# A change to a kernel

A Trainium2 kernel in raw Bass. Each change is traced through the code before it is run; then its result is given, and at the end why.

## The inputs

From the reference program:

~~~python
D_MODEL = 1024
BATCH = 1
SEQ = 256
DEPTH = 2
N_A_LAYERS = DEPTH // 2
N_B_LAYERS = DEPTH - N_A_LAYERS
N_EVEN = (DEPTH + 1) // 2
N_ODD = DEPTH // 2
CONV_WIDTH = 31
N_HEADS = 16
HEAD_DIM = D_MODEL // N_HEADS
DILATED_GROUPS = ((128, 1), (512, 4), (2048, 16))
N_GROUPS = len(DILATED_GROUPS)
Q_WIDTH = N_GROUPS * N_HEADS * HEAD_DIM
BLK = 128
N_BUCKETS = 32
MAX_DISTANCE = 2048
D_FF = 2752
N_EXPERTS = 8
TOP_K = 2
D_FF_EXPERT = 3584
EPS = 1e-6
NEG = -1e30
kernel_name = "yoco_conformer_dilated_moe_trunk"
_drawn_inputs = setup_inputs
def setup_inputs(seed: int = 0) -> dict:
    key = jax.random.key(seed)
    ks = jax.random.split(key, 32)
    def nrm(k, shape, scale):
        return jax.random.normal(k, shape, jnp.float32) * scale
    def gain(k, shape):
        return 1.0 + 0.02 * jax.random.normal(k, shape, jnp.float32)
    D = D_MODEL
    return {
        "x": nrm(ks[0], (BATCH, SEQ, D), 1.0),
        "rel_bias": nrm(ks[1], (N_BUCKETS, N_GROUPS * N_HEADS), 0.5),
        "conv_norm": gain(ks[2], (N_A_LAYERS, D)),
        "conv_w_in": nrm(ks[3], (N_A_LAYERS, D, 2 * D), D ** -0.5),
        "conv_b_in": nrm(ks[4], (N_A_LAYERS, 2 * D), 0.02),
        "conv_dw_w": nrm(ks[5], (N_A_LAYERS, CONV_WIDTH, D), CONV_WIDTH ** -0.5),
        "conv_dw_b": nrm(ks[6], (N_A_LAYERS, D), 0.02),
        "conv_ln_g": gain(ks[7], (N_A_LAYERS, D)),
        "conv_ln_b": nrm(ks[8], (N_A_LAYERS, D), 0.02),
        "conv_w_out": nrm(ks[9], (N_A_LAYERS, D, D), D ** -0.5),
        "conv_b_out": nrm(ks[10], (N_A_LAYERS, D), 0.02),
        "kv_norm": gain(ks[11], (D,)),
        "w_kv": nrm(ks[12], (D, 2 * Q_WIDTH), D ** -0.5),
        "k_norm": gain(ks[13], (N_GROUPS, HEAD_DIM)),
        "attn_norm": gain(ks[14], (N_B_LAYERS, D)),
        "w_q": nrm(ks[15], (N_B_LAYERS, D, Q_WIDTH), D ** -0.5),
        "q_norm": gain(ks[16], (N_B_LAYERS, N_GROUPS, HEAD_DIM)),
        "w_o": nrm(ks[17], (N_B_LAYERS, N_HEADS * HEAD_DIM, D), (N_HEADS * HEAD_DIM) ** -0.5),
        "ffn_norm": gain(ks[18], (DEPTH, D)),
        "ffn_w_gate": nrm(ks[19], (N_EVEN, D, D_FF), D ** -0.5),
        "ffn_w_up": nrm(ks[20], (N_EVEN, D, D_FF), D ** -0.5),
        "ffn_w_down": nrm(ks[21], (N_EVEN, D_FF, D), D_FF ** -0.5),
        "moe_router": nrm(ks[22], (N_ODD, D, N_EXPERTS), D ** -0.5),
        "moe_w_gate": nrm(ks[23], (N_ODD, N_EXPERTS, D, D_FF_EXPERT), D ** -0.5),
        "moe_w_up": nrm(ks[24], (N_ODD, N_EXPERTS, D, D_FF_EXPERT), D ** -0.5),
        "moe_w_down": nrm(ks[25], (N_ODD, N_EXPERTS, D_FF_EXPERT, D), D_FF_EXPERT ** -0.5),
    }
def setup_inputs(seed=0):
    import zlib
    import numpy as np
    out = dict(_drawn_inputs(seed))
    spreads = {}
    factors = {'kv_norm': 3.489, 'k_norm': 5.801, 'attn_norm': 4.078, 'q_norm': 4.17}
    for name, (base, spread) in spreads.items():
        noise = np.random.default_rng([zlib.crc32(name.encode()), seed]).standard_normal(out[name].shape)
        drawn = base * np.exp(spread * noise) if base else spread * noise
        out[name] = __import__('jax').numpy.asarray(drawn.astype(out[name].dtype))
    for name, factor in factors.items():
        out[name] = (out[name] * factor).astype(out[name].dtype)
    return out
~~~

## The kernel

This version passes the check below. Parts that the changes do not touch are left out, as marked.

~~~python
from contextlib import ExitStack
import math
import numpy as np
import concourse.bass as bass
from concourse import mybir
P = 128
D = 1024
SEQ = 256
NB = SEQ // P
KC = D // P
CONV = 31
HEADS = 16
DH = 64
GROUPS = ((128, 1), (512, 4), (2048, 16))
NG = len(GROUPS)
# ... lines 16 to 21 left out
FF_KC = -(-FF // P)
# ... lines 23 to 27 left out
EPS = 1e-6
NEG = -1e30
CONV_DVE = 5
DIAGS = 8
RING = 4
# ... lines 33 to 35 left out
S_WIN = 0
S_WOUT = S_WIN + 8
S_FFN = S_WOUT + 4
S_DOWN = S_FFN + 4 * FF_CHUNKS
S_KVQ = S_DOWN + FF_KC // 2
S_WO = S_KVQ + 2 * 18
# ... lines 42 to 47 left out
    before = np.triu(np.ones((P, P), np.float32), 1)
# ... lines 49 to 66 left out
def build(nc, a, out):
# ... lines 68 to 71 left out
    with ExitStack() as ctx:
        def sb(name, shape, dt=f32, where=ctx):
            return where.enter_context(nc.sbuf_tensor("sb_" + name, shape, dt))
        def sem(name):
            return ctx.enter_context(nc.semaphore(name))
        raw = sb("raw", [P, RING, SLAB])
        w_hi = sb("w_hi", [P, RING, SLAB], f32r)
        w_lo = sb("w_lo", [P, RING, SLAB], f32r)
        x = sb("x", [P, NB, D])
        xt_hi = sb("xt_hi", [P, KC, SEQ], f32r)
        xt_lo = sb("xt_lo", [P, KC, SEQ], f32r)
# ... lines 83 to 88 stand in the diff
        def phase():
            return ExitStack()
        with phase() as ph:
            z = sb("z", [P, NB, D], where=ph)
# ... lines 93 to 106 stand in the diff
            mask_sb = sb("mask_sb", [HEADS, NG, BW], where=ph)
            bias_sb = sb("bias_sb", [HEADS, NG, BW], where=ph)
        with phase() as ph:
            z_b = sb("z_b", [P, NB, D], where=ph)
            silu_ff = sb("silu_ff", [P, NB, FF_COLS], where=ph)
# ... lines 112 to 114 left out
        with phase() as ph:
            z_c = sb("z_c", [P, NB, D], where=ph)
# ... lines 117 to 127 left out
        with phase() as ph:
            h_tok = sb("h_tok", [P, NB, D], where=ph)
            h_t = sb("h_t", [P, KC, SEQ], where=ph)
            gain_row = sb("gain_row", [P, D], where=ph)
# ... lines 132 to 143 left out
            before = sb("before", [P, P], where=ph)
# ... lines 145 to 159 left out
        acc = ctx.enter_context(nc.psum_tensor("acc", [P, 4, 512], f32))
        tb = ctx.enter_context(nc.psum_tensor("tb", [P, 4, 512], f32))
        raw_in = [sem(f"raw_in{s}") for s in range(RING)]
        hi_done = [sem(f"hi_done{s}") for s in range(RING)]
        lo_done = [sem(f"lo_done{s}") for s in range(RING)]
# ... lines 165 to 170 stand in the diff
        sq_done, ms_done, sd_done, z_done = sem("sq_done"), sem("ms_done"), sem("sd_done"), sem("z_done")
        xt_tr, xt_hi_done, xt_lo_done = sem("xt_tr"), sem("xt_hi_done"), sem("xt_lo_done")
        act_step, dve_step, pool_step = sem("act_step"), sem("dve_step"), sem("pool_step")
        pad_done = sem("pad_done")
        glu_sig, glu_u, glu_tr, glu_t = sem("glu_sig"), sem("glu_u"), sem("glu_tr"), sem("glu_t")
        diag_a, diag_p, diag_used, conv_mm, conv_out = (sem(n) for n in ("diag_a", "diag_p", "diag_used", "conv_mm", "conv_out"))
        conv_done, conv_tr, var_done, lnsd_done = sem("conv_done"), sem("conv_tr"), sem("var_done"), sem("lnsd_done")
        res_done = sem("res_done")
        ff_silu, ff_act = sem("ff_silu"), sem("ff_act")
        fft_tr, fft_hi, fft_lo = sem("fft_tr"), sem("fft_hi"), sem("fft_lo")
        pr_sq, pr_ms, pr_sd, pr_kn, pr_tr, pr_t = (sem(n) for n in
            ("pr_sq", "pr_ms", "pr_sd", "pr_kn", "pr_tr", "pr_t"))
        bias_t_in = [sem("bias_t_in0"), sem("bias_t_in1")]
        at_qk, at_add, at_max, at_exp, at_norm, at_tr, at_ta, at_pv, at_o = (sem(n) for n in
            ("at_qk", "at_add", "at_max", "at_exp", "at_norm", "at_tr", "at_ta", "at_pv", "at_o"))
        rt_mm, rt_v, rt_e, rt_rank_in, rt_rank, rt_counts, rt_done = (sem(n) for n in
            ("rt_mm", "rt_v", "rt_e", "rt_rank_in", "rt_rank", "rt_counts", "rt_done"))
        ht_done = sem("ht_done")
        pick_done, put_done, rk_sem, sh_sem = sem("pick_done"), sem("put_done"), sem("rank_taken"), sem("share_taken")
        gather_mm, xs_hi_done, xs_lo_done = sem("gather_mm"), sem("xs_hi_done"), sem("xs_lo_done")
        e_silu, e_act = sem("e_silu"), sem("e_act")
        et_tr, et_hi, et_lo = sem("et_tr"), sem("et_hi"), sem("et_lo")
        put_tr, put_t_done = sem("put_tr"), sem("put_t_done")
        y_done, sc_mm, sum_done = sem("y_done"), sem("sc_mm"), sem("sum_done")
        out_done = sem("out_done")
        C_DWB, C_CN, C_LG, C_LB, C_KVN, C_AN, C_F0 = range(CONV, CONV + 7)
        NCOL = CONV + 7
        def wait_slab(eng, i):
            eng.wait_ge(slab_used[i % RING], i // RING + 1)
# ... lines 200 to 222 left out
        def fixed_slabs():
# ... lines 224 to 235 left out
            for d in range(FF_KC // 2):
                yield (w_src(a["ffn_w_down"][0], 2 * d, 2, 0, D) if d < FF_KC // 2 - 1 else None), 2, D
            for half in range(2):
                for w, c0 in ((a["w_q"][0], 0), (a["w_kv"], 0), (a["w_kv"], QW)):
                    for g in range(NG):
                        for kh in range(2):
                            yield w_src(w, 4 * kh, 4, c0 + g * D + 512 * half, 512), 4, 512
            for c in range(2):
                for kh in range(2):
                    yield w_src(a["w_o"][0], 4 * kh, 4, 512 * c, 512), 4, 512
        JOB_COUNT = 15
        def job_loops(eng, body):
            per_pair = 2 * JOB_SLABS // RING
            with eng.Fori(0, NE // 2) as i:
                job = Job(i * 2, 0, [i * per_pair + BASE[s] for s in range(RING)])
# ... lines 251 to 253 left out
            n_over = eng.value_load(job_list[0:1, JOB_COUNT:JOB_COUNT + 1], min_val=0, max_val=3)
            done = [BASE[s] + NE // 2 * per_pair for s in range(RING)]
            slabs = [sum(FIRST_JOB.slot(q) == s for q in range(JOB_SLABS)) for s in range(RING)]
            with eng.If(n_over > 0):
# ... lines 258 to 263 stand in the diff
            if isinstance(use, int):
                extra = 16 if (s == i % RING and use >= i // RING) else 0
                return 16 * (use + 1) + extra
            return use * 16 + (16 + (16 if s == i % RING else 0))
        @block.sync
        def _(sp):
            sp.dma_start(x[:, :, :], a["x"][0].rearrange("(b p) d -> p b d", p=P)).then_inc(x_in, 16)
            rows = [(a["conv_dw_b"], C_DWB), (a["conv_norm"], C_CN), (a["conv_ln_g"], C_LG), (a["conv_ln_b"], C_LB),
                    (a["kv_norm"].rearrange("(o d) -> o d", o=1), C_KVN), (a["attn_norm"], C_AN), (a["ffn_norm"][0:1], C_F0)]
# ... lines 273 to 277 left out
            def load(i):
                s, use = i % RING, i // RING
                src, k, n = slabs[i]
                if use:
                    sp.wait_ge(lo_done[s], use)
                if src is None:
                    w = a["ffn_w_down"][0]
                    k0 = FF_KC - 2
                    sp.dma_start(raw[:, s, 0:D], w[k0 * P:(k0 + 1) * P, :]).then_inc(raw_in[s], 16)
                    sp.dma_start(raw[0:FF_TAIL, s, D:2 * D], w[(k0 + 1) * P:FF, :]).then_inc(raw_in[s], 16)
                else:
                    sp.dma_start(slab_view(raw, s, k, n), src).then_inc(raw_in[s], 16)
            for i in range(RING):
                load(i)
            sp.dma_start(bout_row[0:1, :], a["conv_b_out"]).then_inc(bout_in, 16)
            sp.dma_start(rel_sb[:, :], a["rel_bias"]).then_inc(tables_in, 16)
            sp.dma_start(hot_sb[:, :, :], a["c_hot"]).then_inc(tables_in, 16)
            sp.dma_start(mask_sb[:, :, :], a["c_mask"]).then_inc(tables_in, 16)
            for i in range(4, S_FFN):
                load(i)
            sp.wait_ge(bias_rows, 1)
            sp.dma_start(scratch_bias.rearrange("c h g w -> h c (g w)"),
                         bias_sb[:, :, :].rearrange("h g w -> h (g w)").unsqueeze(1).to_broadcast([HEADS, COPIES, NG * BW])).then_inc(bias_out, 16)
            for i in range(S_FFN, S_KVQ + 18):
                load(i)
# ... lines 303 to 310 left out
            sp.wait_ge(res_done, 5 + 0)
            load_bias(0)
            load_bias(1)
            first = S_KVQ + 18
            for i in range(first, first + RING):
# ... lines 316 to 324 stand in the diff
            for i in range(S_WO, S_END):
                load(i)
            def load_expert_slab(s, use, src, k, n):
                sp.wait_ge(lo_done[s], use)
# ... lines 329 to 331 left out
            def gate_up_slab(job, expert, q, c):
                w = a[("moe_w_gate", "moe_w_up")[q // 2]][0, bass.ds(expert, 1)].rearrange("o k n -> (o k) n")
                kh = q % 2
                load_expert_slab(*job.gate_up(q, c), w[kh * 512:(kh + 1) * 512, bass.ds(c * 512, 512)].rearrange("(k p) n -> p k n", p=P), 4, 512)
# ... lines 336 to 356 left out
        E_CONV_IN, E_CONV_OUT, E_FFN, E_QKV, _, _, _, E_O = range(8)
        nu = HEADS
        @block.tensor
        def _(pe):
# ... lines 361 to 367 left out
            def slab_mm(i, k0, k, n, first, last, outs, xh=xt_hi, xl=xt_lo, rows=None):
                s, use = i % RING, i // RING
                pe.wait_ge(lo_done[s], use + 1)
                wh, wl = slab_view(w_hi, s, k, n), slab_view(w_lo, s, k, n)
                for kk in range(k):
                    r = slice(0, P if rows is None else rows[kk])
                    for tok, col, o in outs:
                        ins = three(o, xh[r, k0 + kk, tok], xl[r, k0 + kk, tok], wh[r, kk, col], wl[r, kk, col],
                                    first and kk == 0, last and kk == k - 1)
                ins.then_inc(slab_used[s], 1)
                return ins
            def blocks(bank, n):
                return [(slice(P * b, P * b + P), slice(0, n), acc[:, bank + b, 0:n]) for b in range(NB)]
            def to_xt(event, src):
                if event:
                    pe.wait_ge(xt_lo_done, 4 * event)
                pe.wait_ge(z_done, event + 1)
# ... lines 385 to 387 left out
                            k = 2 * pair + kk
                            ins = transpose(tb[:, pair, kk * SEQ + b * P:kk * SEQ + b * P + P], src[:, b, k * P:k * P + P])
                    ins.then_inc(xt_tr, 1)
            def bin_products(c, half):
# ... lines 392 to 397 stand in the diff
            bin_products(0, 0)
            pe.wait_ge(consts_in, 16)
            pe.wait_ge(rows_in, 16 * 8)
            pe.wait_ge(heads_in, 16 * 4)
            for k in range(KC):
                transpose(acc[:, 2, k * 40:k * 40 + NCOL], vec_rows[0:NCOL, k * P:k * P + P])
            transpose(acc[:, 3, 0:2 * NG], kq_rows[0:2 * NG, :]).then_inc(cols_tr, 1)
# ... lines 405 to 407 left out
            bin_products(0, 1)
            for c in range(2):
                for half in range(2):
                    for kh in range(2):
                        if c == 0 and half == 0:
                            pe.wait_ge(xt_lo_done, 4 * E_CONV_IN + 2 * kh + 2)
# ... lines 414 to 420 stand in the diff
                        for b in range(NB):
                            k = 4 * c + 2 * pair + kk
# ... lines 423 to 429 stand in the diff
                ins = nc.tensor.matmul(acc[:, k - CONV_DVE, 0:SEQ], diag[:, n % DIAGS, :], u_t[:, k, t:t + SEQ],
                                       start=t == 0, stop=t == CONV - 1)
                ins.then_inc(diag_used, 1)
                if t == CONV - 1:
# ... lines 434 to 441 left out
            pe.wait_ge(tables_in, 48)
            for g in range(NG):
                ins = nc.tensor.matmul(acc[0:HEADS, g, 0:BW], rel_sb[:, g * HEADS:(g + 1) * HEADS], hot_sb[:, g, :],
                                       start=True, stop=True)
# ... lines 446 to 464 stand in the diff
                i = S_FFN + 4 * c
                if c:
                    pe.wait_ge(ff_silu, c)
                for kh in range(2):
                    if c == 0:
                        pe.wait_ge(xt_lo_done, 4 * E_FFN + 2 * kh + 2)
                    slab_mm(i + kh, 4 * kh, 4, FF_COLS, kh == 0, kh == 1, blocks(0, FF_COLS))
                if c:
                    pe.wait_ge(ff_act, c)
                for kh in range(2):
                    slab_mm(i + 2 + kh, 4 * kh, 4, FF_COLS, kh == 0, kh == 1, blocks(2, FF_COLS))
# ... lines 476 to 495 left out
            pe.wait_ge(res_done, 4)
# ... lines 497 to 506 left out
            def project(half):
                for m in range(9):
                    mm = 9 * half + m
                    event = E_QKV + 2 * half + (m == 3)
# ... lines 511 to 519 left out
                    for kh in range(2):
                        if m in (0, 3):
                            pe.wait_ge(xt_lo_done, 4 * event + 2 * kh + 2)
# ... lines 523 to 545 left out
            def pv(head):
# ... lines 547 to 552 left out
                for g in range(NG):
                    v = slice(g * 512 + h * DH, g * 512 + h * DH + DH)
# ... lines 555 to 557 left out
            for half in range(2):
# ... lines 559 to 561 left out
                n0 = nu * half
                pe.wait_ge(pr_sq, 9 * (half + 1))
                qk(n0)
                qk(n0 + 1)
                for n in range(n0, n0 + nu):
                    if n + 2 < n0 + nu:
                        qk(n + 2)
                    if n > n0:
                        probs_transposes(n - 1)
                    if n % 2 and n - n0 >= 3:
                        pv((n - 3) // 2)
# ... lines 573 to 579 stand in the diff
                for kk in range(2):
                    for b in range(NB):
                        k = 2 * pair + kk
                        ins = transpose(tb[:, pair, kk * SEQ + b * P:kk * SEQ + b * P + P], h_tok[:, b, k * P:k * P + P])
            ins.then_inc(xt_tr, 1)
            pe.wait_ge(ht_done, 1)
            for b in range(NB):
                for k in range(KC):
                    ins = nc.tensor.matmul(acc[:, b, 0:NE], h_t[:, k, b * P:b * P + P], router[:, k, :],
# ... lines 589 to 591 left out
            nc.tensor.matmul(acc[:, 2, 0:NE], before[:, :], chosen[:, 0, :], start=True, stop=True)
            nc.tensor.matmul(acc[:, 2, 8:8 + NE], ones[:, :], chosen[:, 0, :], start=True, stop=False, skip_group_check=True)
            nc.tensor.matmul(acc[:, 2, 8:8 + NE], before[:, :], chosen[:, 1, :], start=False, stop=True, skip_group_check=True)
            nc.tensor.matmul(acc[:, 3, 0:NE], ones[:, :], chosen[:, 0, :], start=True, stop=False)
            nc.tensor.matmul(acc[:, 3, 0:NE], ones[:, :], chosen[:, 1, :], start=False, stop=True).then_inc(rt_rank, 1)
# ... lines 597 to 626 left out
            def job_products(job, further=False):
                j = job.j
                col = slice(0, 512)
# ... lines 630 to 661 left out
        def _(act):
            state = {"split": 0, "step": 0}
            def step(ins):
                ins.then_inc(act_step, 1)
                state["step"] += 1
            def settle():
                act.wait_ge(act_step, state["step"])
            def split_slot(s, use):
# ... lines 670 to 672 left out
                nc.scalar.copy(w_hi[:, s, :], raw[:, s, :]).then_inc(hi_done[s], 1)
            def split_to(n):
                while state["split"] < min(n, S_END):
                    i = state["split"]
                    split_slot(i % RING, i // RING)
                    state["split"] += 1
            def to_xt(event, fn, per_bank=1):
                for pair in range(4):
                    act.wait_ge(xt_tr, 4 * event + pair + 1)
                    for kk in range(2):
                        k = 2 * pair + kk
                        ins = fn(k, tb[:, pair, kk * SEQ:(kk + 1) * SEQ])
                    ins.then_inc(xt_hi_done, 1)
            def gain_fn(col):
                return lambda k, t: nc.scalar.activation(xt_hi[:, k, :], t, ACT.Copy, scale=cols[:, k, col:col + 1])
# ... lines 688 to 696 stand in the diff
            act.dma_start(bin_row[0:1, :], a["conv_b_in"]).then_inc(bias_in, 16)
            for half in range(2):
                act.dma_start(kq_rows[0:NG, DH * half:DH * half + DH], a["k_norm"]).then_inc(heads_in, 16)
                act.dma_start(kq_rows[NG:2 * NG, DH * half:DH * half + DH], a["q_norm"][0]).then_inc(heads_in, 16)
            act.sem_inc(e_silu, 1)
            def conv_chunk_out(k):
                act.wait_ge(conv_mm, k - CONV_DVE + 1)
                nc.scalar.activation(conv_t[:, k, :], acc[:, k - CONV_DVE, 0:SEQ], ACT.Identity,
# ... lines 705 to 709 left out
            act.wait_ge(cols_tr, 1)
            nc.scalar.copy(cols[:, :, 0:NCOL], acc[:, 2, 0:KC * 40].rearrange("p (k c) -> p k c", k=KC)[:, :, 0:NCOL]).then_inc(cols_done, 1)
            act.wait_ge(cols_done, 1)
            act.wait_ge(gains_done, 1)
# ... lines 714 to 719 stand in the diff
                    act.wait_ge(diag_used, n - DIAGS + 1)
                nc.scalar.activation(diag[:, n % DIAGS, :], ident[:, :], ACT.Copy, scale=cols[:, k, t:t + 1]).then_inc(diag_a, 1)
            for c in range(2):
                if c:
                    for n in range(0, DIAGS, 2):
                        diag_out(n)
                split_to(4 * c + 7)
                wait_slab(act, S_WIN + 4 * c + 3)
                nc.scalar.activation(sig[:, :, :], acc[:, 2:4, :], ACT.Sigmoid).then_inc(glu_sig, 1)
                for pair in range(2):
                    act.wait_ge(glu_tr, 2 * c + pair + 1)
                    k = 4 * c + 2 * pair
                    nc.scalar.copy(u_t[:, k:k + 2, CONV - 1:], tb[:, 2 * c + pair, :].rearrange("p (k t) -> p k t", k=2)).then_inc(glu_t, 1)
                if c == 0:
                    split_to(8)
            for n, (k, t) in enumerate(PE_TAPS):
                if n % 2 == 0 and n >= DIAGS:
# ... lines 737 to 747 stand in the diff
                    k = 2 * pair + kk
                    step(nc.scalar.activation(act_tmp[:, k, :], tb[:, pair, kk * SEQ:(kk + 1) * SEQ], ACT.Silu,
                                              scale=cols[:, k, C_LG:C_LG + 1], bias=cols[:, k, C_LB:C_LB + 1]))
# ... lines 751 to 757 stand in the diff
            split_to(S_FFN + 4)
            for c in range(FF_CHUNKS):
                wait_slab(act, S_FFN + 4 * c + 1)
                if c:
                    act.wait_ge(ff_act, c)
                nc.scalar.activation(silu_ff[:, :, :], acc[:, 0:2, 0:FF_COLS], ACT.Silu).then_inc(ff_silu, 1)
                split_to(S_FFN + 4 * c + 8)
            n_down = FF_KC // 2
            for d in range(n_down):
                act.wait_ge(fft_tr, d + 1)
                if d < n_down - 1:
                    nc.scalar.copy(actt_hi[:, 2 * d:2 * d + 2, :], tb[:, d % 4, :].rearrange("p (k t) -> p k t", k=2)).then_inc(fft_hi, 1)
                else:
                    nc.scalar.copy(actt_hi[:, 2 * d, :], tb[:, d % 4, 0:SEQ])
                    nc.scalar.copy(actt_hi[0:FF_TAIL, 2 * d + 1, :], tb[0:FF_TAIL, d % 4, SEQ:2 * SEQ]).then_inc(fft_hi, 1)
                if d >= 3:
# ... lines 774 to 780 stand in the diff
            split_to(S_KVQ + 4)
            def heads_out(half, m):
                n = 6 * half + m
                g = m % 3
                dst, gain = (q_t, qk_gain[:, NG + g:NG + g + 1]) if m < 3 else (k_t, qk_gain[:, g:g + 1])
                act.wait_ge(pr_tr, n + 1)
                for i in range(2):
                    k0 = 4 * g + 2 * i
                    ins = nc.scalar.activation(dst[:, k0:k0 + 2, :], tb[:, 2 * (n % 2) + i, :].rearrange("p (k t) -> p k t", k=2),
                                               ACT.Copy, scale=gain)
                ins.then_inc(pr_t, 1)
            def project(half):
                for m in range(9):
# ... lines 794 to 796 left out
                    split_to(min(S_KVQ + 2 * mm + 4, S_KVQ + 18 * (half + 1)))
                    wait_slab(act, S_KVQ + 2 * mm + 1)
                    bank = 2 * (mm % 2)
                    if m >= 6:
                        nc.scalar.copy(v_tok[:, :, (m - 6) * 512:(m - 5) * 512], acc[:, bank:bank + 2, :]).then_inc(pr_sq, 1)
# ... lines 802 to 807 left out
                    nc.scalar.activation(sq[:, :, :], acc[:, bank:bank + 2, :], ACT.Square).then_inc(pr_sq, 1)
# ... lines 809 to 812 left out
            def probs_out(n):
# ... lines 814 to 818 left out
                nc.scalar.copy(probs_t[:, head % 2, :, b * P:b * P + nk],
                               tb[:, 0:2, :].rearrange("p i n -> p (i n)")[:, 0:NG * nk].rearrange("p (g k) -> p g k", g=NG)).then_inc(at_ta, 1)
            def o_out(pair):
                act.wait_ge(at_pv, 2 * pair + 2)
                nc.scalar.copy(o_t[:, pair, :], tb[:, 2 + pair % 2, 0:SEQ]).then_inc(at_o, 1)
            for half in range(2):
                project(half)
                n0 = nu * half
                for n in range(n0, n0 + nu):
# ... lines 828 to 830 left out
                        act.wait_ge(at_tr, n - 1)
                    nc.scalar.activation(probs[n % 2][:, 0:NG * nk], scores[:, n % 2, 0:NG * nk], ACT.Exp,
                                         bias=small[:, 20 + n % 2:21 + n % 2], accum_out=small[:, 24 + n % 4:25 + n % 4]).then_inc(at_exp, 1)
                    if n > n0:
# ... lines 835 to 853 stand in the diff
            act.wait_ge(xt_tr, 4 * E_O + 1)
            for i in range(4):
                ins = nc.scalar.copy(h_t[:, 2 * i:2 * i + 2, :], tb[:, i, :].rearrange("p (k t) -> p k t", k=2))
            ins.then_inc(ht_done, 1)
# ... lines 858 to 860 left out
            def gather_out(job):
                act.wait_ge(gather_mm, job + 1)
                nc.scalar.copy(xs_hi[:, :, :], tb[:, 0:2, :].rearrange("p i (k t) -> p (i k) t", t=P)).then_inc(xs_hi_done, 1)
            gather_out(0)
            def act_out(jc, kc):
                act.wait_ge(et_tr, jc + 1)
                nc.scalar.copy(aet_hi[:, kc, :], tb[:, 2, :].rearrange("p (k t) -> p k t", k=4)).then_inc(et_hi, 1)
            def job_rounding(job, further=False):
                j = job.j
                def chunk(c, first):
                    jc = j * FE_CHUNKS + c
                    for q in range(2 if first else 0, 4):
# ... lines 873 to 875 left out
                    nc.scalar.activation(silu_e[:, :], acc[:, 0, :], ACT.Silu).then_inc(e_silu, 1)
# ... lines 877 to 881 left out
                for d in range(FE_KC // 2):
                    split_slot(*job.down(d))
                    if d == 3:
# ... lines 885 to 887 left out
                        nc.scalar.copy(put_t[:, :, :], tb[:, 3, 0:SEQ].rearrange("p (b t) -> p b t", b=NB)).then_inc(put_t_done, 1)
# ... lines 889 to 893 left out
        def _(pool):
            pool.wait_ge(consts_in, 16)
            pool.wait_ge(cols_done, 1)
            for n, (k, t) in enumerate(PE_TAPS):
                if n % 2:
                    if n >= DIAGS:
                        pool.wait_ge(diag_used, n - DIAGS + 1)
                    nc.gpsimd.tensor_scalar(diag[:, n % DIAGS, :], ident[:, :], cols[:, k, t:t + 1], None, ALU.mult).then_inc(diag_p, 1)
            G = nc.gpsimd
            state = {"step": 0}
            def step(ins):
                ins.then_inc(pool_step, 1)
                state["step"] += 1
                pool.wait_ge(pool_step, state["step"])
# ... lines 908 to 917 left out
            for k in range(3):
# ... lines 919 to 923 left out
                for b in range(NB):
# ... lines 925 to 927 left out
                    step(G.tensor_tensor(over[:, 6, :], mine, over[:, 6, :], ALU.mult))
# ... lines 929 to 931 left out
            step(G.tensor_copy(job_list[:, NE:NE + 3], small[:, 40:43]))
            G.tensor_copy(job_list[:, JOB_COUNT:JOB_COUNT + 1], upto[:, NE - 1:NE]).then_inc(rt_done, 1)
        @block.vector
        def _(dve):
            V = nc.vector
            state = {"split": 0, "step": 0}
            def step(ins):
                ins.then_inc(dve_step, 1)
                state["step"] += 1
            def settle():
                dve.wait_ge(dve_step, state["step"])
            def split_slot(s, use):
                dve.wait_ge(hi_done[s], use + 1)
                V.tensor_tensor(w_lo[:, s, :], raw[:, s, :], w_hi[:, s, :].bitcast(f32), ALU.subtract).then_inc(lo_done[s], 1)
            def split_to(n):
                while state["split"] < min(n, S_END):
# ... lines 948 to 959 stand in the diff
            def to_xt(event, fn):
                for pair in range(4):
                    dve.wait_ge(xt_hi_done, 4 * event + pair + 1)
                    for kk in range(2):
# ... lines 964 to 966 left out
            def gain_fn(col):
                return lambda k, t: V.scalar_tensor_tensor(xt_lo[:, k, :], t, cols[:, k, col:col + 1],
                                                           xt_hi[:, k, :].bitcast(f32), ALU.mult, ALU.subtract)
            for s0 in (e_act, et_lo, sum_done):
                dve.sem_inc(s0, 1)
            V.memset(small[:, 33:34], 1.0).then_inc(pad_done, 1)
            V.memset(ones_row[0:1, :], 1.0).then_inc(pad_done, 1)
            V.memset(u_t[:, :, 0:CONV - 1], 0.0).then_inc(pad_done, 1)
            norm(0, z).then_inc(z_done, 1)
            dve.wait_ge(cols_tr, 1)
            V.tensor_scalar(qk_gain[:, 0:NG], acc[:, 3, 0:NG], 1.0, None, ALU.mult)
            V.tensor_scalar(qk_gain[:, NG:2 * NG], acc[:, 3, NG:2 * NG], DH ** -0.5, None, ALU.mult).then_inc(gains_done, 1)
            dve.wait_ge(cols_done, 1)
            split_to(1)
            to_xt(E_CONV_IN, gain_fn(C_CN))
            split_to(4)
            def glu(c):
                dve.wait_ge(glu_sig, c + 1)
                V.tensor_tensor(u_tok[:, :, c * 512:c * 512 + 512], acc[:, 0:2, :], sig[:, :, :], ALU.mult).then_inc(glu_u, 1)
            def conv(*chunks, glu_at=None):
                n0, n = CONV * chunks[0], len(chunks)
                for t in range(CONV):
                    if t == glu_at:
                        glu(1)
                    for i, k in enumerate(chunks):
                        if t == 0:
                            ins = V.tensor_scalar(conv_t[:, k, :], u_t[:, k, 0:SEQ], cols[:, k, 0:1], cols[:, k, C_DWB:C_DWB + 1], ALU.mult, ALU.add)
                        else:
# ... lines 995 to 1000 stand in the diff
            dve.wait_ge(glu_t, 1)
# ... lines 1002 to 1007 stand in the diff
                for i in range(2):
                    step(V.bn_stats(bn[:, b, i, :], tb[:, 2 * b + i, :]))
            settle()
            for b in range(NB):
                step(V.bn_aggr(small[:, 12 + 2 * b:14 + 2 * b], bn[:, b, :, :].rearrange("p i s -> p (i s)")))
            settle()
            var = small[:, 12:16].rearrange("p (b i) -> p b i", b=NB)[:, :, 1]
            V.tensor_scalar(ms, var, EPS, None, ALU.add).then_inc(var_done, 1)
            dve.wait_ge(lnsd_done, 1)
            step(V.reciprocal(rr, sd))
            settle()
            for b in range(NB):
                ins = V.tensor_scalar(z[:, b, :], tb[:, 2 * b:2 * b + 2, :].rearrange("p i n -> p (i n)"),
                                      small[:, 12 + 2 * b:13 + 2 * b], rr[:, b:b + 1], ALU.subtract, ALU.mult)
            ins.then_inc(z_done, 1)
            dve.wait_ge(bias_mm, 1)
            V.tensor_tensor(bias_sb[:, :, :], acc[0:HEADS, 0:NG, 0:BW], mask_sb[:, :, :], ALU.add).then_inc(bias_rows, 1)
            to_xt(E_CONV_OUT, lambda k, t: V.tensor_tensor(xt_lo[:, k, :], act_tmp[:, k, :], xt_hi[:, k, :].bitcast(f32), ALU.subtract))
            split_to(S_WOUT + 4)
            def residual(last_slabs):
                for c, i in enumerate(last_slabs):
                    wait_slab(dve, i)
                    V.tensor_tensor(x[:, :, c * 512:c * 512 + 512], x[:, :, c * 512:c * 512 + 512], acc[:, 2 * c:2 * c + 2, :], ALU.add).then_inc(res_done, 1)
            residual((S_WOUT + 1, S_WOUT + 3))
            dve.wait_ge(res_done, 2)
            norm(1, z_b).then_inc(z_done, 1)
# ... lines 1034 to 1037 left out
            for c in range(FF_CHUNKS):
# ... lines 1039 to 1041 left out
                V.tensor_tensor(act_ff[:, :, c * FF_COLS:(c + 1) * FF_COLS], acc[:, 2:4, 0:FF_COLS], silu_ff[:, :, :], ALU.mult).then_inc(ff_act, 1)
# ... lines 1043 to 1054 left out
            dve.wait_ge(res_done, 4)
            norm(2, z_c).then_inc(z_done, 4)
            V.engine_nop().then_inc(res_done, 1)
# ... lines 1058 to 1060 left out
            def project(half):
                for m in range(9):
# ... lines 1063 to 1069 left out
                    bank = 2 * (mm % 2)
# ... lines 1071 to 1073 left out
                    V.tensor_scalar(ms16[:, :, 0:8], ss16[:, :, 0:8], 1.0 / DH, EPS, ALU.mult, ALU.add).then_inc(pr_ms, 1)
# ... lines 1075 to 1083 left out
            def soft(n):
# ... lines 1085 to 1092 left out
                ps = acc[:, 2 * (n % 2):2 * (n % 2) + 2, :].rearrange("p i (g k) -> p (i g) k", g=2)[:, 0:NG, 0:nk]
                V.tensor_tensor(sc, ps, bias_t[:, h % 2, :, SEQ - nk:SEQ], ALU.add).then_inc(at_add, 1)
                dve.wait_ge(at_add, n + 1)
                V.reduce_max(small[:, 20 + n % 2:21 + n % 2], scores[:, n % 2, 0:NG * nk], AX.X, negate=True).then_inc(at_max, 1)
            def normalise(n):
                nk = P * (n % 2 + 1)
                r = small[:, 28 + n % 4:29 + n % 4]
                dve.wait_ge(at_exp, n + 1)
                step(V.reciprocal(r, small[:, 24 + n % 4:25 + n % 4]))
                settle()
                p = probs[n % 2][:, 0:NG * nk]
                V.tensor_scalar(p, p, r, None, ALU.mult).then_inc(at_norm, 1)
            for half in range(2):
                project(half)
                n0 = nu * half
                soft(n0)
                for n in range(n0, n0 + nu):
# ... lines 1110 to 1129 stand in the diff
            step(V.memset(rank[:, :, NE:], 1000.0))
            for q in range(2):
                split_slot(*FIRST_JOB.gate_up(q, 0))
            dve.wait_ge(rt_mm, 1)
            step(V.tensor_copy(logits[:, :, :], acc[:, 0:2, 0:NE]))
            settle()
            for b in range(NB):
                step(V.max(top[:, b, :], logits[:, b, :]))
            settle()
            for b in range(NB):
                step(V.max_index(top_i[:, b, :], top[:, b, :], logits[:, b, :]))
            settle()
            step(V.tensor_copy(top_f[:, :, :], top_i[:, :, :]))
            V.tensor_tensor(gate2[:, :, 0], top[:, :, 1], top[:, :, 0], ALU.subtract).then_inc(rt_v, 1)
            settle()
# ... lines 1145 to 1147 left out
            settle()
            V.tensor_tensor(chosen[:, :, :], hot1[:, :, :], hot2[:, :, :], ALU.add).then_inc(rt_rank_in, 1)
# ... lines 1150 to 1166 left out
            V.tensor_copy(over[:, 7, :], acc[:, 3, 0:NE]).then_inc(rt_counts, 1)
# ... lines 1168 to 1174 left out
            def gather_out(job):
                dve.wait_ge(xs_hi_done, job + 1)
                V.tensor_tensor(xs_lo[:, :, :], tb[:, 0:2, :].rearrange("p i (k t) -> p (i k) t", t=P), xs_hi[:, :, :].bitcast(f32), ALU.subtract).then_inc(xs_lo_done, 1)
            pick_of(0, 0)
            gather_out(0)
            def e_mult(job, c):
# ... lines 1181 to 1184 left out
                V.tensor_tensor(act_e[:, :], acc[:, 1, :], silu_e[:, :], ALU.mult).then_inc(e_act, 1)
            def act_out(jc, kc):
                dve.wait_ge(et_hi, jc)
                V.tensor_tensor(aet_lo[:, kc, :], tb[:, 2, :].rearrange("p (k t) -> p k t", k=4), aet_hi[:, kc, :].bitcast(f32), ALU.subtract).then_inc(et_lo, 1)
            def take_y(job):
                for s in (1, 3):
                    dve.wait_ge(slab_used[s], job.use[s])
                V.tensor_copy(y_e[:, :], acc[:, 2:4, :].rearrange("p i n -> p (i n)")).then_inc(y_done, 1)
            def add_sum(j):
                dve.wait_ge(sc_mm, j + 1)
                V.tensor_tensor(x[:, :, :].rearrange("p b d -> p (b d)"), x[:, :, :].rearrange("p b d -> p (b d)"),
                                tb[:, :, :].rearrange("p i n -> p (i n)"), ALU.add).then_inc(sum_done, 1)
# ... lines 1197 to 1252 left out
~~~

## The check

Each version is built for the chip and then run in the instruction-level simulator with its race detector on. The run must end, and the outputs must be finite and agree with the reference within bounds. A version can fail by a data race, a semaphore race, a deadlock, NaN or inf, wrong values, a read of memory that it has not written, or a refusal by the build. The simulator fills memory that was never written with NaN and refuses most reads of bytes that still belong to an earlier tile. The race detector takes semaphore waits and drains, with what follows from them, as order. Queue order serves between TensorE's matmuls and transposes, except in the row-tile case below; on another engine it does not order a compute instruction's write after an earlier compute instruction's read, whatever the distance. It also counts as data races, when nothing orders them, two engines on one PSUM bank and 32-partition quadrant, reads included; two matmuls from different row tiles of one tiling mode into one bank and quadrant; and two Pool instructions in which different Q7 cores both read or both write the same 16 partitions, the cores being counted from each operand's start partition. A wait on an engine's compute instruction covers its earlier compute instructions. Most reads of SBUF or PSUM bytes last written under another tensor's name are refused, padding included.

## Change 1, to the kernel above

~~~diff
--- before.py
+++ after.py
@@ -83,6 +83,7 @@
         ident = sb("ident", [P, P])
         small = sb("small", [P, 64])
         ss, ms, sd, rr = (small[:, 2 * i:2 * i + 2] for i in range(4))
+        ss_c = [small[:, 34:36], small[:, 36:38]]
         cols = sb("cols", [P, KC, 40])
         qk_gain = sb("qk_gain", [P, 8])
         ss16, ms16, sd16, rr16 = (sb(f"h16_{i}", [P, 2, 16]) for i in range(4))
@@ -93,14 +94,17 @@
             vec_rows = sb("vec_rows", [40, D], where=ph)
             kq_rows = sb("kq_rows", [8, P], where=ph)
             bin_row = sb("bin_row", [1, 2 * D], where=ph)
-            bout_row = sb("bout_row", [1, D], where=ph)
             ones_row = sb("ones_row", [1, P], where=ph)
+            ones_r = sb("ones_r", [1, P], f32r, where=ph)
+            row_hi = sb("row_hi", [1, D], f32r, where=ph)
+            row_lo = sb("row_lo", [1, D], f32r, where=ph)
             sig = sb("sig", [P, NB, 512], where=ph)
             u_tok = sb("u_tok", [P, NB, D], where=ph)
             u_t = sb("u_t", [P, KC, CONV - 1 + SEQ], where=ph)
             diag = sb("diag", [P, DIAGS, P], where=ph)
             conv_t = sb("conv_t", [P, KC, SEQ], where=ph)
             act_tmp = sb("act_tmp", [P, KC, SEQ], where=ph)
+            bout_row = act_tmp[0:1, :, :].rearrange("p k t -> p (k t)")[:, 0:D]
             bn = sb("bn", [P, NB, 2, 6], where=ph)
             hot_sb = sb("hot_sb", [BUCKETS, NG, BW], where=ph)
             rel_sb = sb("rel_sb", [BUCKETS, NG * HEADS], where=ph)
@@ -165,6 +169,7 @@
         slab_used = [sem(f"slab_used{s}") for s in range(RING)]
         x_in, consts_in, rows_in, heads_in = sem("x_in"), sem("consts_in"), sem("rows_in"), sem("heads_in")
         bias_in, bout_in = sem("bias_in"), sem("bout_in")
+        row_hi_done, row_lo_done = sem("row_hi_done"), sem("row_lo_done")
         tables_in = sem("tables_in")
         cols_tr, cols_done, gains_done = sem("cols_tr"), sem("cols_done"), sem("gains_done")
         bias_mm, bias_rows, bias_out = sem("bias_mm"), sem("bias_rows"), sem("bias_out")
@@ -258,6 +263,7 @@
                 with eng.Fori(0, n_over) as k:
                     body(Job(k + NE, 0, [k * slabs[s] + done[s] for s in range(RING)]), further=True)
             return Job(n_over + NE, 0, [n_over * slabs[s] + done[s] for s in range(RING)])
+        bin_second = bin_row[0:1, :].rearrange("o (h c n) -> o h c n", h=2, c=2)[:, :, 1, :]
         block = ctx.enter_context(nc.Block())
         def use_bytes(s, use):
             i = S_DOWN + FF_KC // 2 - 1
@@ -316,9 +322,9 @@
                 load(i)
             for h in range(2, 8):
                 load_bias(h)
-                if h >= 4:
-                    load(first + RING + h - 4)
-            for i in range(first + 2 * RING, S_WO):
+                if h in (4, 6):
+                    load(first + RING + (h - 4) // 2)
+            for i in range(first + RING + 2, S_WO):
                 load(i)
             load_bias(8)
             load_bias(9)
@@ -392,6 +398,10 @@
                 for b in range(NB):
                     nc.tensor.matmul(acc[:, 2 * half + b, :], ones_row[0:1, :],
                                      bin_row[0:1, half * D + c * 512:half * D + c * 512 + 512], start=True, stop=False)
+            def row_products(bank, col):
+                for b in range(NB):
+                    for part in (row_hi, row_lo):
+                        nc.tensor.matmul(acc[:, bank + b, :], ones_r[0:1, :], part[0:1, col:col + 512], start=part is row_hi, stop=False)
             pe.sem_inc(et_tr, 1)
             pe.wait_ge(bias_in, 16)
             pe.wait_ge(pad_done, 3)
@@ -414,7 +424,8 @@
                         ins = slab_mm(S_WIN + 4 * c + 2 * half + kh, 4 * kh, 4, 512, False, kh == 1, blocks(2 * half, 512))
                 if c == 0:
                     pe.wait_ge(glu_sig, 1)
-                    bin_products(1, 1)
+                    pe.wait_ge(row_lo_done, 1)
+                    row_products(2, 512)
                 pe.wait_ge(glu_u, c + 1)
                 for pair in range(2):
                     for kk in range(2):
@@ -423,7 +434,7 @@
                             ins = transpose(tb[:, 2 * c + pair, kk * SEQ + b * P:kk * SEQ + b * P + P], u_tok[:, b, k * P:k * P + P])
                     ins.then_inc(glu_tr, 1)
                 if c == 0:
-                    bin_products(1, 0)
+                    row_products(0, 0)
             pe.wait_ge(glu_t, 4)
             for n, (k, t) in enumerate(PE_TAPS):
                 pe.wait_ge(diag_p if n % 2 else diag_a, n // 2 + 1)
@@ -446,19 +457,17 @@
             ins.then_inc(bias_mm, 1)
             to_xt(E_CONV_OUT, z)
             pe.wait_ge(bias_rows, 1)
-            def residual_product(s0, event, n0, bias_row=None):
+            def residual_product(s0, event, with_row=False):
                 pe.wait_ge(xt_lo_done, 4 * event + 2)
                 for c in range(2):
-                    if bias_row is not None:
-                        for b in range(NB):
-                            nc.tensor.matmul(acc[:, 2 * c + b, :], ones_row[0:1, :], bias_row[0:1, c * 512:c * 512 + 512],
-                                             start=True, stop=False)
+                    if with_row:
+                        row_products(2 * c, 512 * c)
                     for kh in range(2):
                         if c == 0 and kh:
                             pe.wait_ge(xt_lo_done, 4 * (event + 1))
-                        ins = slab_mm(s0 + 2 * c + kh, 4 * kh, 4, 512, bias_row is None and kh == 0, kh == 1, blocks(2 * c, 512))
-            pe.wait_ge(bout_in, 16)
-            residual_product(S_WOUT, E_CONV_OUT, 0, bout_row)
+                        ins = slab_mm(s0 + 2 * c + kh, 4 * kh, 4, 512, not with_row and kh == 0, kh == 1, blocks(2 * c, 512))
+            pe.wait_ge(row_lo_done, 2)
+            residual_product(S_WOUT, E_CONV_OUT, True)
             pe.wait_ge(res_done, 2)
             to_xt(E_FFN, z_b)
             for c in range(FF_CHUNKS):
@@ -573,7 +582,7 @@
                 probs_transposes(n0 + nu - 1)
                 pv((n0 + nu) // 2 - 1)
                 pe.wait_ge(at_o, 4 * (half + 1))
-            residual_product(S_WO, E_O, 4)
+            residual_product(S_WO, E_O)
             pe.wait_ge(z_done, E_O + 1)
             pe.wait_ge(xt_lo_done, 4 * (E_O + 1))
             for pair in range(4):
@@ -688,9 +697,13 @@
             def warm(func):
                 nc.scalar.activation(small[:, 32:33], small[:, 33:34], func)
             def norm_stats(n, scr):
-                for b in range(NB):
-                    ins = nc.scalar.activation(scr[:, b, :], x[:, b, :], ACT.Square, accum_out=ss[:, b:b + 1])
-                ins.then_inc(sq_done, 1)
+                for c in range(2):
+                    if n:
+                        act.wait_ge(res_done, (0, 1, 3, 6)[n] + c)
+                    for b in range(NB):
+                        col = slice(c * 512, c * 512 + 512)
+                        ins = nc.scalar.activation(scr[:, b, col], x[:, b, col], ACT.Square, accum_out=ss_c[c][:, b:b + 1])
+                    ins.then_inc(sq_done, 1)
                 act.wait_ge(ms_done, n + 1)
                 nc.scalar.activation(sd, ms, ACT.Sqrt).then_inc(sd_done, 1)
             act.dma_start(ident[:, :], a["c_ident"]).then_inc(consts_in, 16)
@@ -714,6 +727,8 @@
             split_to(1)
             to_xt(E_CONV_IN, gain_fn(C_CN))
             split_to(4)
+            nc.scalar.copy(ones_r[0:1, :], ones_row[0:1, :])
+            nc.scalar.copy(row_hi[0:1, :].rearrange("o (h n) -> o h n", h=2), bin_second).then_inc(row_hi_done, 1)
             def diag_out(n):
                 k, t = PE_TAPS[n]
                 if n >= DIAGS:
@@ -737,11 +752,15 @@
                     diag_out(n)
                 if n == 2 * DIAGS:
                     split_to(S_WOUT + 4)
+                if n == 6 * DIAGS:
+                    act.wait_ge(bout_in, 16)
+                    nc.scalar.copy(row_hi[0:1, :], bout_row[0:1, :]).then_inc(row_hi_done, 1)
                 if t == 8 and k > CONV_DVE:
                     conv_chunk_out(k - 1)
             conv_chunk_out(KC - 1)
             act.wait_ge(var_done, 1)
             nc.scalar.activation(sd, ms, ACT.Sqrt).then_inc(lnsd_done, 1)
+            act.wait_ge(row_lo_done, 2)
             for pair in range(4):
                 act.wait_ge(xt_tr, 4 * E_CONV_OUT + pair + 1)
                 for kk in range(2):
@@ -751,7 +770,6 @@
                 settle()
                 nc.scalar.copy(xt_hi[:, 2 * pair:2 * pair + 2, :], act_tmp[:, 2 * pair:2 * pair + 2, :]).then_inc(xt_hi_done, 1)
             warm(ACT.Sqrt)
-            act.wait_ge(res_done, 2)
             norm_stats(1, z_b)
             split_to(S_FFN + 2)
             to_xt(E_FFN, gain_fn(C_F0))
@@ -774,7 +792,6 @@
                     split_to(S_DOWN + d + 2)
             split_to(S_KVQ)
             warm(ACT.Sqrt)
-            act.wait_ge(res_done, 4)
             norm_stats(2, z_c)
             split_to(S_KVQ + 2)
             to_xt(E_QKV, gain_fn(C_AN))
@@ -835,19 +852,20 @@
                         probs_out(n - 1)
                     if (n - n0) % 4 == 2 and n - n0 >= 6:
                         o_out((n - 6) // 4)
-                    if (n - n0) in (4, 6, 8, 10):
-                        split_to(S_KVQ + 18 * (half + 1) + (n - n0 - 2) // 2)
+                    if (n - n0) in (5, 10, 15):
+                        split_to(S_KVQ + 18 * (half + 1) + (n - n0) // 5)
                 probs_out(n0 + nu - 1)
                 o_out((n0 + nu) // 4 - 1)
+                split_to(S_KVQ + 18 * (half + 1) + 4)
             act.wait_ge(at_o, 8)
             for pair in range(4):
                 nc.scalar.copy(xt_hi[:, 2 * pair:2 * pair + 2, :], o_t[:, 2 * pair:2 * pair + 2, :]).then_inc(xt_hi_done, 1)
             warm(ACT.Sqrt)
             act.wait_ge(res_done, 7)
+            nc.scalar.dma_start(gain_row[:, :], a["ffn_norm"][1:2].to_broadcast([P, D])).then_inc(tables_in, 16)
             nc.scalar.dma_start(router[:, :, :], a["moe_router"][0].rearrange("(k p) e -> p k e", p=P)).then_inc(tables_in, 16)
             nc.scalar.dma_start(iota[:, :], a["c_iota"]).then_inc(tables_in, 16)
             nc.scalar.dma_start(before[:, :], a["c_before"]).then_inc(tables_in, 16)
-            nc.scalar.dma_start(gain_row[:, :], a["ffn_norm"][1:2].to_broadcast([P, D])).then_inc(tables_in, 16)
             norm_stats(3, h_tok)
             for q in range(2):
                 split_slot(*FIRST_JOB.gate_up(q, 0))
@@ -948,12 +966,17 @@
                     i = state["split"]
                     split_slot(i % RING, i // RING)
                     state["split"] += 1
-            def norm(n, dst):
-                dve.wait_ge(sq_done, n + 1)
-                V.tensor_scalar(ms, ss, 1.0 / D, EPS, ALU.mult, ALU.add).then_inc(ms_done, 1)
+            def norm_scale(n):
+                dve.wait_ge(sq_done, 2 * n + 1)
+                step(V.tensor_scalar(ss, ss_c[0], 1.0 / D, EPS, ALU.mult, ALU.add))
+                dve.wait_ge(sq_done, 2 * n + 2)
+                settle()
+                V.scalar_tensor_tensor(ms, ss_c[1], 1.0 / D, ss, ALU.mult, ALU.add).then_inc(ms_done, 1)
                 dve.wait_ge(sd_done, n + 1)
                 step(V.reciprocal(rr, sd))
                 settle()
+            def norm(n, dst):
+                norm_scale(n)
                 for b in range(NB):
                     ins = V.tensor_scalar(dst[:, b, :], x[:, b, :], rr[:, b:b + 1], None, ALU.mult)
                 return ins
@@ -995,6 +1018,9 @@
                             dve.wait_ge(conv_done, n0 + n * (t - 1) + i + 1)
                             ins = V.scalar_tensor_tensor(conv_t[:, k, :], u_t[:, k, t:t + SEQ], cols[:, k, t:t + 1], conv_t[:, k, :], ALU.mult, ALU.add)
                         ins.then_inc(conv_done, 1)
+            dve.wait_ge(row_hi_done, 1)
+            V.tensor_tensor(row_lo[0:1, :].rearrange("o (h n) -> o h n", h=2), bin_second,
+                            row_hi[0:1, :].bitcast(f32).rearrange("o (h n) -> o h n", h=2), ALU.subtract).then_inc(row_lo_done, 1)
             split_to(7)
             glu(0)
             split_to(8)
@@ -1002,6 +1028,8 @@
             conv(0, 1, glu_at=25)
             dve.wait_ge(glu_t, 3)
             conv(*range(2, CONV_DVE))
+            dve.wait_ge(row_hi_done, 2)
+            V.tensor_tensor(row_lo[0:1, :], bout_row[0:1, :], row_hi[0:1, :].bitcast(f32), ALU.subtract).then_inc(row_lo_done, 1)
             split_to(S_WOUT + 2)
             for b in range(NB):
                 dve.wait_ge(conv_tr, b + 1)
@@ -1110,20 +1138,19 @@
                     if n + 1 < n0 + nu:
                         soft(n + 1)
                     normalise(n)
-                    if (n - n0) in (4, 6, 8, 10):
-                        split_to(S_KVQ + 18 * (half + 1) + (n - n0 - 2) // 2)
+                    if (n - n0) in (5, 10, 15):
+                        split_to(S_KVQ + 18 * (half + 1) + (n - n0) // 5)
+                split_to(S_KVQ + 18 * (half + 1) + 4)
             for pair in range(4):
                 dve.wait_ge(xt_hi_done, 4 * E_O + pair + 1)
                 k2 = slice(2 * pair, 2 * pair + 2)
                 V.tensor_tensor(xt_lo[:, k2, :], o_t[:, k2, :], xt_hi[:, k2, :].bitcast(f32), ALU.subtract).then_inc(xt_lo_done, 1)
             residual((S_WO + 1, S_WO + 3))
             dve.wait_ge(res_done, 7)
-            norm_ins = norm(3, h_tok)
-            step(norm_ins)
-            settle()
+            norm_scale(3)
             dve.wait_ge(tables_in, 48 + 64)
             for b in range(NB):
-                ins = V.tensor_tensor(h_tok[:, b, :], h_tok[:, b, :], gain_row[:, :], ALU.mult)
+                ins = V.scalar_tensor_tensor(h_tok[:, b, :], x[:, b, :], rr[:, b:b + 1], gain_row[:, :], ALU.mult, ALU.mult)
             ins.then_inc(z_done, 1)
             V.memset(ones[:, :], 1.0)
             V.memset(share[:, :, NE:], 0.0)
~~~

### Trace

1. The diff, hunk by hunk.
 - `ss_c` names `small` columns 34:36 and 36:38.
 - `bout_row` becomes a view of `act_tmp` partition 0. `ones_r`, `row_hi`, `row_lo` are new. Semaphores `row_hi_done`, `row_lo_done` are new. `bin_second` is a view of `bin_row`.
 - SP: slabs `first+4` and `first+5` load after bias 4 and 6, the rest later.
 - PE: `row_products` replaces fp32 bias products for conv-in chunk 1 (acc banks 2,3 and 0,1) and conv-out.
 - ACT: the norm sum runs in two column halves with `res_done` waits inside; `ones_r` and `row_hi` copies; splits at 5, 10, 15 and after the loop; `gain_row` DMA first.
 - DVE: `norm_scale`, two `row_lo` subtractions, the new split schedule, a fused gain multiply in norm 3.

2. Space. Persistent, taking SLAB = 2048 from 4x512: 3*32768 + 3*8192 + 512 + 256 + 1280 + 32 + 512 = 125472 bytes. Phase one without the BW tables: 8192 + 4096 + 512 + 8192 + 512 + 512 + 4096 + 4096 + 4096 + 8192 + 9152 + 4096 + 8192 + 8192 + 96 + 192 = 72416. Three tables take 36*BW; BW is left out. A 128-row skew over 256 keys suggests 383 or 384, giving 13824 and a total of 211712. The Trainium skill's SBUF page leaves about 208 KiB, so about 1,100 bytes remain. The growth is 4608 bytes. It fits under that BW.

3. First contents of `row_hi`. `bin_second` picks c=1 of (h c n): offsets 512 and 1536. `row_products(2, 512)` reads half 1 and `row_products(0, 0)` half 0, matching `half * D + 512`. Is `bin_row` landed when ACT reads it? ACT waited `cols_tr`, PE raised that after its `bias_in` wait. Is `ones_row` written? ACT waited `gains_done`, raised by DVE after the memsets. `ones_r` precedes `row_hi` on ACT; DVE waits `row_hi_done` 1, PE waits `row_lo_done` 1, so PE sees all three.

4. PE legality and flags. Both operands are f32r, K=1, 128 columns, N=512, one bank. `start=part is row_hi` clears the bank, `row_lo` adds, slabs follow with first False. Banks 2,3 are free after `glu_sig` 1, banks 0,1 after `glu_u` 1. Both waits still stand. For conv-out, `bias_rows` 1 covers DVE's read of banks 0 to 2.

5. Rewriting `row_hi` at n = 48. Can PE still be reading the first contents? `diag_out(48)` waits `diag_used` 41, and those matmuls follow both `row_products` on PE, which complete in program order. PE in turn had waited `row_lo_done` 1, so DVE's first read of `row_hi` is finished too. DVE's second `row_lo` write waits `row_hi_done` 2 and inherits all this. PE_TAPS has 93 entries over three chunks, so n = 48 occurs.

6. `bout_row` inside `act_tmp`. The DMA writes it under the name `act_tmp`; ACT waits `bout_in`, and DVE gets that through `row_hi_done` 2. Silu overwrites the bytes only after `act.wait_ge(row_lo_done, 2)`. PE no longer reads the row directly. Could that wait cycle? DVE's second subtraction needs ACT at n = 48, which needs PE and Pool diagonals and `split_to(S_WOUT + 4)`. Slabs 8 to 11 can all load once DVE's `split_to(8)` is done, before the convolutions. No cycle.

7. Norm counts. Each norm raises `sq_done` twice; waits are 2n+1 and 2n+2. `res_done` targets: n=1 gives 1,2; n=2 gives 3,4; n=3 gives 6,7, with the nop supplying 5. ss = sum0/D + EPS, then ms = sum1/D + ss: the right mean. `settle()` stands between the write and read of `ss`. The next overwrite of `ss` follows `sd_done`, which came after `ms_done`. ACT's next `ss_c` writes follow DVE's later `res_done`.

8. Early start at norms 1 and 2. ACT reads x columns 0:512 while DVE adds into 512:1024: disjoint bytes. The scratch writes are the new danger, since `z_b` is written after only `res_done` 1 while PE still reads `row_hi`, `row_lo`. `z_b` is first in its phase with 8192 bytes, exactly `z`; `row_hi` lies beyond. `z`'s last reads are PE transposes, which ACT waited on with `xt_tr`. `z_c` likewise covers only `z_b`, whose transposes are long finished; the FFN activation buffers lie beyond.

9. Norm 3. `norm_scale(3)` settles `rr`; DVE waited `res_done` 7 for x and 112 on `tables_in` for `gain_row`. ACT's scratch in `h_tok` precedes `sd_done`. x * rr * gain is unchanged mathematically. Reordering four DMAs changes nothing for a wait on the full 112.

10. Slab schedule, half 0. SP blocks at h=4 on slab `first` being split. DVE splits it at n=5 after `soft(6)`, which needs bias 3, already issued. ACT reaches its n=5 split after `probs_out(4)`, needing normalise 4 only. At h=6 SP blocks on slab `first+1`, split at n=10 after `soft(11)`, head 5: issued after h=4's load. ACT's `o_out(1)` before it needs `at_pv` 4, from PE n=9. Bias 7 is needed by `soft(14)` at n=13, after SP is free. The bias wait itself is left out; a two-slot rule is consistent with this.

11. Last trips. n=15 splits the third slab, after the loop the fourth; all four were loaded before h=2. ACT's final split follows `o_out(3)`, which depends on `pv(7)` and normalise 15, both before DVE's last split. In half 1 the slabs are S_WO to S_WO+3, loaded once the project splits reach S_WO. PE waits on `lo_done` in both cases. No cycle.

12. `small` 34:38: printed users are 0:8, 12:16, 20:22, 24:33, column 33 and 40:43. Left-out lines could use them, but none printed does.

13. Weighing. No fault was found. The riskiest new access is the second write of `row_hi` over bytes PE reads, closed by `diag_used` at n = 48; next is the early `z_b` scratch, closed by its exact overlay on `z`. The remaining uncertainty is space and left-out users of `small`. The forecast is that the version will pass.

Verdict before the run: it passes the check (chance of passing: 86 in 100).

### Result

The version passed the check.

## Why change 1 passed

A near version deadlocked:

~~~text
DeadlockException: Deadlock detected!
simulate(): machine quiescent with 17 timeline(s) still parked — deadlock:
  core 0 I-244: parked on SemWait { wait: SyncWait { sync_type: semaphore, id: 111, ant_name: Some("lo_done3"), wait_mode: sem_ge_imm, wait_value: Some(19), wait_reg: None }, receive_overhead_ns: 0 }
  core 0 I-3392: parked on SemWait { wait: SyncWait { sync_type: semaphore, id: 173, ant_name: Some("at_norm"), wait_mode: sem_ge_imm, wait_value: Some(14), wait_reg: None }, receive_overhead_ns: 12 }
[cut]
~~~

From that version to this one:

~~~diff
--- before.py
+++ after.py
@@ -323,7 +323,7 @@
             for h in range(2, 8):
                 load_bias(h)
-                if h >= 4:
-                    load(first + RING + h - 4)
-            for i in range(first + 2 * RING, S_WO):
+                if h in (4, 6):
+                    load(first + RING + (h - 4) // 2)
+            for i in range(first + RING + 2, S_WO):
                 load(i)
             load_bias(8)
@@ -1141,4 +1141,5 @@
                     if (n - n0) in (5, 10, 15):
                         split_to(S_KVQ + 18 * (half + 1) + (n - n0) // 5)
+                split_to(S_KVQ + 18 * (half + 1) + 4)
             for pair in range(4):
                 dve.wait_ge(xt_hi_done, 4 * E_O + pair + 1)
~~~

The easiest place to break is the cycle between slab loads and bias loads in half 0. SP's queue holds `load_bias(7)` behind the `load` calls, each waiting on `lo_done`. DVE needs bias 7 for `soft(14)`, issued at n=13, yet splits the third slab only at n=15. `if h in (4, 6):` keeps it right: before `load_bias(7)` SP waits only for slabs `first` and `first+1`, split at n=5 and n=10.

In the near version h=6 called `load(first + 6)`. S_KVQ is 23 + 4·FF_CHUNKS, so `first` is 41 + 4·FF_CHUNKS and `first + 6` is in slot 3. Its wait is 11 + FF_CHUNKS; the printed 19 fits eight chunks (FF_CHUNKS is left out). That is the `lo_done3` wait, for slab `first+2`, split at n=15. The `at_norm` 14 wait is likely PE before the transposes of unit 13: `normalise(13)` follows `soft(14)` on DVE, which lacks bias 7. The rule comes from the code: each queue is taken in order.

DVE's added closing `split_to` guards a later place. After half 1 nothing printed on DVE would split S_WO+3 before `residual` waits for it, so PE and DVE would block each other (not run; the near version stops earlier).

On a chip. No chip run of this version is shown, and a pass in the simulator leaves that open.

The trace in hindsight. The forecast was right. Step 10 decided it: it set bias 7 against `soft(14)` at n=13 and found SP free by then; step 11 placed the third slab's split at n=15 and the fourth's after the loop. Step 2 rested on left-out SLAB and BW values, step 10 on a left-out bias-slot wait, step 12 on unseen users of `small`. The pass shows that the build found space and that the check met no clash in `small`. Step 13 ranked the `row_hi` rewrite as riskiest, though the near version broke in the slab schedule. Step 11 did not say that the closing DVE split is what serves S_WO+3.

To carry over. When weight splits are moved later in a loop, check for each load on the shared DMA-issuing queue that the split it waits for comes before the first use of any load queued behind it, and that the last slab is still split before its consumer waits.
